# A change to a kernel

A Trainium2 kernel in Tile. Each change is traced through the code before it is run; then its result is given, and at the end why.

## The inputs

From the reference program:

~~~python
D_MODEL = 1024
BATCH = 1
SEQ = 256
DEPTH = 2
D_CONV_A = 512
CONV_A_WIDTH = 3
D_CONV_B = 512
CONV_B_WIDTH = 31
N_HEADS = 16
HEAD_DIM = 64
D_ATTN = N_HEADS * HEAD_DIM
BLOCK_Q = 128
N_GROUPS = 4
EXPERTS_PER_GROUP = 8
N_EXPERTS = N_GROUPS * EXPERTS_PER_GROUP
TOP_K = 2
D_EXPERT = 512
ROW_CHUNK = 256
LN_EPS = 1e-5
DEEPNORM_ALPHA = (2 * DEPTH) ** 0.25
DEEPNORM_BETA = (8 * DEPTH) ** -0.25
N_EVEN = (DEPTH + 1) // 2
N_ODD = DEPTH // 2
D_IN_EVEN = 3 * D_CONV_A + 2 * D_CONV_B
D_MIX_EVEN = D_CONV_A + D_CONV_B
RMS_EPS = 1e-6
ROPE_THETA = 500000.0
SSD_HEAD_DIM = 64
SSD_D_INNER = D_MODEL
SSD_HEADS = SSD_D_INNER // SSD_HEAD_DIM
SSD_GROUPS = 4
SSD_D_STATE = 128
SSD_CONV = 4
SSD_CHUNK = 256
SSD_CONV_DIM = SSD_D_INNER + 2 * SSD_GROUPS * SSD_D_STATE
DIL_PAIRS = ((128, 1), (512, 4), (2048, 16))
DIL_HEAD_DIM = 64
DIL_HEADS_PER_GROUP = 8
DIL_HEADS = DIL_HEADS_PER_GROUP * len(DIL_PAIRS)
DIL_QKV = DIL_HEADS * DIL_HEAD_DIM
MOBA_HEAD_DIM = 64
def setup_inputs(seed=0):
    out = dict(first_inputs(seed))
    for name, value in second_inputs(seed + 1).items():
        if name != "x":
            out[name + "_2"] = value
    return out
def setup_inputs(seed=0):
    import zlib
    import numpy as np
    out = dict(_drawn_inputs(seed))
    spreads = {}
    factors = {'even_conv_b_bias': 3.97,
     'even_norm_b_b': 7.411,
     'router_group_b': 8.0,
     'router_expert_b': 6.291,
     'even_conv_b_2': 6.188,
     'even_q_norm_2': 8.0,
     'even_k_norm_2': 8.0,
     'odd_norm_w_2': 5.751,
     'odd_q_norm_2': 8.0,
     'odd_k_norm_2': 8.0}
    for name, (base, spread) in spreads.items():
        noise = np.random.default_rng([zlib.crc32(name.encode()), seed]).standard_normal(out[name].shape)
        drawn = base * np.exp(spread * noise) if base else spread * noise
        out[name] = jnp.asarray(drawn.astype(out[name].dtype))
    for name, factor in factors.items():
        out[name] = (out[name] * factor).astype(out[name].dtype)
    return out
~~~

## The kernel

This version passes the check below. Parts that the changes do not touch are left out, as marked.

~~~python
from contextlib import ExitStack
import numpy as np
import concourse.bass as bass
import concourse.tile as tile
from concourse import mybir
from concourse.bass import ds
from concourse.masks import make_identity
F32 = mybir.dt.float32
F32R = mybir.dt.float32r
BF = mybir.dt.bfloat16
I32 = mybir.dt.int32
AF = mybir.ActivationFunctionType
OP = mybir.AluOpType
AX = mybir.AxisListType
ENG = mybir.EngineType
T = 256
D = 1024
KD = D // 128
DX = 512
NE = 32
# ... lines 21 to 23 left out
RMS_EPS = 1e-6
NEG = -1e30
SLAB = 2048
def _offsets(parts):
    table, o = {}, 0
    for nm, w in parts:
        table[nm] = (o, w)
# ... lines 31 to 33 left out
SMALL_B = _offsets([("wr", 2 * 8 * 40), ("br", 2), ("lncol", 4 * 16), ("norm_e", 8), ("norm_o", 8), ("ssd_norm", 8), ("cb2", 16),
                    ("cw2", 64), ("qkcol", 4), ("qk16", 64), ("dt_bias", 16), ("a_log", 16), ("d_skip", 8), ("wdt", 128), ("hm", 2),
# ... lines 36 to 40 left out
def _dense_order():
    order = []
    def blocks(name, cols, rows=KD):
        for c in cols:
            for k0 in range(0, rows, 4):
                order.append((name, k0 * 128, c if isinstance(c, list) else [(c, 512)]))
    def pairs(name, rows=KD):
        for k0 in range(0, rows, 4):
            for c in (0, 512):
                order.append((name, k0 * 128, [(c, 512)]))
    blocks("even_w_in", [[(1536, 256), (2048, 256)], [(1792, 256), (2304, 256)], 512, 1024, 0])
# ... lines 52 to 58 stand in the diff
    return order
DENSE = _dense_order()
def kernel_body(tc, A, out, stop=None):
    nc = tc.nc
    st = ExitStack()
    with st:
        _body(tc, nc, A, out, stop, st)
def _body(tc, nc, A, out, stop, st):
    PE, DVE, ACT, POOL, SP = nc.tensor, nc.vector, nc.scalar, nc.gpsimd, nc.sync
    const = st.enter_context(tc.tile_pool(name="const", bufs=1))
    mm_p = st.enter_context(tc.tile_pool(name="mm", bufs=2, space=bass.MemoryType.PSUM))
    tp_p = st.enter_context(tc.tile_pool(name="tp", bufs=2, space=bass.MemoryType.PSUM))
    def pool(name, bufs=1, side=None):
        return tc.tile_pool(name=name, bufs=bufs, reuse_waits="tile", **({"side": side} if side else {}))
    def mm(name="mm"):
        return mm_p.tile([128, 1024], F32, name=name, tag="mm")
    def tp(name="tp", tag="tp"):
        if tag == "tp":
            tag = "tp%d" % (state["tp"] % 2)
            state["tp"] += 1
        return tp_p.tile([128, 512], F32, name=name, tag=tag)
    seq = []
    state = {"tp": 0, "issued": 0, "used": 0}
    tiles = {}
# ... lines 83 to 98 left out
    def issue_ahead(upto=None):
        while state["issued"] < (len(seq) if upto is None else upto):
# ... lines 101 to 105 left out
            t = rings[free[0]][0].tile([128, SLAB], F32, name="slab", tag="slab")
            ap = seq[i]
            v = t.rearrange("p (a f) -> p a f", a=ap.shape[1])
            for a in ((slice(0, 2), slice(2, 4)) if i == 0 else (slice(None),)):
# ... lines 110 to 129 left out
    xn = const.tile([128, 2, D], F32, name="xn")
    smallA = const.tile([128, SMALL_A[1]], F32, name="smallA")
    smallB = const.tile([128, SMALL_B[1]], F32, name="smallB")
    keep = st.enter_context(tc.tile_pool(name="keep", bufs=1))
    def pair(nm, shape=(KD, T)):
        return (keep.tile([128] + list(shape), F32R, name=nm + "h", tag="xh"),
                keep.tile([128] + list(shape), F32R, name=nm + "l", tag="xl"))
# ... lines 137 to 139 left out
    def sm(nm, i=None, n=1):
        t, table = (smallA, SMALL_A[0]) if nm in SMALL_A[0] else (smallB, SMALL_B[0])
        o, w = table[nm]
        return t[:, o:o + w] if i is None else t[:, o + i:o + i + n]
    ident = const.tile([128, 128], F32, name="ident")
    make_identity(nc, ident)
    ones = const.tile([128, 128], F32, name="ones")
    DVE.memset(ones, 1.0)
    diff = const.tile([128, 128], F32, name="diff")
    POOL.iota(diff, pattern=[[1, 128]], base=0, channel_multiplier=-1, allow_small_or_imprecise_dtypes=True)
    iota = const.tile([128, 128], F32, name="iota")
    POOL.iota(iota, pattern=[[1, 128]], base=0, channel_multiplier=0, allow_small_or_imprecise_dtypes=True)
    iom = const.tile([128, 8], F32, name="iom")
    DVE.tensor_scalar(iom, iota[:, 0:8], -8.0, None, op0=OP.add)
    onesb = const.tile([128, 128], BF, name="onesb")
    DVE.memset(onesb, 1.0)
    before = const.tile([128, 128], BF, name="before")
    DVE.tensor_scalar(before, diff, 0.0, None, op0=OP.is_gt)
    beforef = const.tile([128, 128], F32, name="beforef")
# ... lines 159 to 166 stand in the diff
    DVE.memset(epsc[:, 0:1], LN_EPS)
    DVE.memset(epsc[:, 1:2], RMS_EPS)
    def split(ap, hi, lo, scale=None):
        if scale is None:
            ACT.copy(hi, ap)
            DVE.tensor_sub(lo, ap, hi.bitcast(F32))
        else:
            ACT.activation(hi, ap, AF.Copy, scale=scale)
            DVE.scalar_tensor_tensor(lo, ap, scale, hi.bitcast(F32), op0=OP.mult, op1=OP.subtract)
# ... lines 176 to 180 left out
    def silu(dst, x):
        ACT.activation(dst, x, AF.Tanh, scale=0.5)
        DVE.scalar_tensor_tensor(dst, dst, 1.0, x, op0=OP.add, op1=OP.mult)
    def split_half(pool, s, i):
        wh = pool.tile([128, 2, 512], F32R, name="wh", tag="wh", bufs=NSPLIT)
        wl = pool.tile([128, 2, 512], F32R, name="wl", tag="wl", bufs=NSPLIT)
        src = s[:, i * 1024:(i + 1) * 1024].rearrange("p (k f) -> p k f", k=2)
        with tc.high_priority(offset=PRIO):
            i = ACT.copy(wh, src)
            eng = lo_eng.pop(0) if len(lo_eng) > 1 else lo_eng[0]
            j = eng.tensor_tensor(wl, src, wh.bitcast(F32), op=OP.subtract)
        return wh, wl, i, j
    def split_slab(pool):
        pre = state.pop("pre", None)
        s = None if pre else next_slab()
        for i in range(2):
            wh, wl, _, _ = pre[i] if pre else split_half(pool, s, i)
            yield 2 * i, wh, wl
    def block_T(pool, xh, xl, nk=KD):
        ps = mm().rearrange("p (c t) -> p c t", c=4)
        for k0 in range(0, nk, 4):
            for k1, wh, wl in split_slab(pool):
                for c in range(4):
                    for k in range(2):
                        cs = slice(c * 128, (c + 1) * 128)
                        kk = k0 + k1 + k
                        first, last = kk == 0 and c % 2 == 0, kk == nk - 1 and c % 2 == 1
                        PE.matmul(ps[:, c], wh[:, k, cs], xh[:, kk], start=first, stop=False, skip_group_check=True)
                        PE.matmul(ps[:, c], wh[:, k, cs], xl[:, kk], start=False, stop=False, skip_group_check=True)
                        PE.matmul(ps[:, c], wl[:, k, cs], xh[:, kk], start=False, stop=last, skip_group_check=True)
        return ps
    def half_N(pool, xh, xl, ps, k0, first, last, behind={}):
        for k1, wh, wl in split_slab(pool):
            for tt in range(2):
                ts = slice(tt * 128, (tt + 1) * 128)
# ... lines 216 to 224 left out
        ps = [m[:, 0:512], m[:, 512:1024]]
        for k0 in range(0, nk, 4):
# ... lines 227 to 229 left out
    def ln_gb(pool, l, which, rows):
        ACT.dma_start(rows[0:8], A["lnrows"])
        gb = pool.tile([128, 2, D], F32, name="gb", tag="gb", bufs=1)
# ... lines 233 to 240 left out
    def ln_rows(pool, l, which):
        gb = pool.tile([128, 2, D], F32, name="gb", tag="gb", bufs=1)
# ... lines 243 to 246 left out
    def ln_col(l, which, k):
        return (sm("lncol", (2 * which) * 16 + l * 8 + k), sm("lncol", (2 * which + 1) * 16 + l * 8 + k))
# ... lines 249 to 260 left out
        for tt in range(2):
# ... lines 262 to 276 left out
    def small(nm, *shape, dt=F32):
        return rt.tile([128] + list(shape), dt, name=nm)
    def router(l):
# ... lines 280 to 282 left out
        DVE.tensor_tensor(wg, wr, bc(sm("lncol", l * 8, 8)[:, :, None], [128, KD, 40]), op=OP.mult)
# ... lines 284 to 286 left out
        rb = small("rb", 1)
        DVE.tensor_add(rb[0:40], q[0:40, 0:1], sm("br", l)[0:40])
        return wg, rb
    def mix_end(l, pool, xh, xl, m2, gb, xhat, xTm, wg, rb):
# ... lines 291 to 320 left out
        for tt in range(2):
            for h in range(2):
                hs = slice(h * 512, (h + 1) * 512)
                eng = DVE if tt else POOL
# ... lines 325 to 343 left out
        for tt in range(2):
# ... lines 345 to 356 left out
        for tt in range(2):
# ... lines 358 to 370 left out
        for tt in range(2):
# ... lines 372 to 376 left out
        DVE.scalar_tensor_tensor(den, r, 1.0, gs, op0=OP.add, op1=OP.mult)
# ... lines 378 to 382 left out
        for tt in range(2):
# ... lines 384 to 390 left out
        for tt in range(2):
# ... lines 392 to 403 left out
        ctr = small("ctr", 4)
        DVE.memset(ctr[:, 0:1], 0.0)
        return (ends, tot, ctr), last
    def moe(l, lg, xnh, xnl, right):
        with ExitStack() as ms:
# ... lines 409 to 478 left out
            def overflow(ends, tot, ctr):
# ... lines 480 to 483 left out
                with pool("over") as po, tc.For_i(0, nv):
                    i = ctr[:, 0:1]
                    oh = po.tile([128, 3, NE], F32, name="oh", bufs=1)
# ... lines 487 to 503 left out
                    xg, back = gather(128, iota, [bc(r2[:, tt, 0:1], [128, 128]) for tt in range(2)],
                                      [bc(r2[:, tt, 1:2], [128, 128]) for tt in range(2)],
                                      po.tile([128, KD, 128], F32, name="xgo"), po.tile([128, 1, T], F32, name="backo"))
# ... lines 507 to 518 left out
                    DVE.tensor_scalar(ctr[:, 0:1], ctr[:, 0:1], 1.0, None, op0=OP.add)
# ... lines 520 to 531 left out
            for tt in range(2):
                ACT.activation(xn[:, tt], xn[:, tt], AF.Copy, scale=ALPHA)
            overflow(*over)
            for g in range(NE // 4):
                if g == NE // 8:
                    gb = ln_gb(pe, l, 1, pe.tile([128, D], F32, name="lnr"))
# ... lines 538 to 546 left out
            for tt in range(2):
                for h in range(2):
                    PE.matmul(q[tt][h], ident, xn[:, tt, h * 512:(h + 1) * 512], start=True, stop=False)
            y = result(experts(hT, 0, 4))
            xhat = pe.tile([128, 2, D], F32, name="xhat", tag="xg")
            for tt in range(2):
                s = small("bns%d" % tt, 2, 6)
                for h in range(2):
                    PE.matmul(q[tt][h], back[:, 1, tt * 128:(tt + 1) * 128], y[:, h * 512:(h + 1) * 512],
                              start=False, stop=True)
                    DVE.bn_stats(s[:, h], q[tt][h])
                ln_hat(tt, q[tt], s, xhat[:, tt])
        return xhat, gb
    def presplit(pool):
# ... lines 561 to 568 stand in the diff
                for tt in range(2):
# ... lines 570 to 576 stand in the diff
                j = DVE.tensor_scalar(x, src, g, b, op0=OP.mult, op1=OP.add)
                DVE.tensor_sub(xl[:, k0 + k], x, xh[:, k0 + k].bitcast(F32))
                if k0 + k in (1, 3):
                    order(i, pre[k0 // 2][2])
                    order(j, pre[k0 // 2][3])
        for tt in range(2):
# ... lines 583 to 614 stand in the diff
    with pool("p0") as p, pool("p0w", 2) as pw, ExitStack() as es:
        pr = es.enter_context(pool("p0r", side="right"))
        xT = p.tile([128, KD, T], F32, name="xT", tag="xT")
        xh, xl = pair("x")
        xTd = A["xT"]
# ... lines 620 to 629 left out
        for k in range(0, KD, 2):
            split(xT[:, k:k + 2], xh[:, k:k + 2], xl[:, k:k + 2])
        sg = p.tile([128, 4, T], F32, name="sg", tag="sg")
        val = pr.tile([128, 4, T], F32, name="val")
        gpad = pr.tile([128, 4, 30 + T], F32, name="gpad")
# ... lines 635 to 640 stand in the diff
        cb, ya = both[:, 0:4], both[:, 4:8]
        def gates(b):
            ps = block_T(pw, xh, xl)
            c = slice(2 * b, 2 * b + 2)
            ACT.activation(sg[:, c], ps[:, 2:4], AF.Tanh, scale=0.5)
            DVE.scalar_tensor_tensor(gpad[:, c, 30:30 + T], sg[:, c], 1.0, ps[:, 0:2], op0=OP.add, op1=OP.mult)
        def tap(c, j):
            DVE.scalar_tensor_tensor(cb[:, c], gpad[:, c, j:j + T], taps[:, j * 4 + c:j * 4 + c + 1], cb[:, c],
                                     op0=OP.mult, op1=OP.add)
        def taps_of(cs, j0):
            return [lambda c=c, j=j: tap(c, j) for j in range(j0, 31) for c in cs]
        def run(todo, n):
            for f in todo[:n]:
                f()
            del todo[:n]
        gates(0)
        DVE.tensor_scalar(taps, sm("conv_b"), 0.5, None, op0=OP.mult)
        for c in range(2):
            ACT.activation(cb[:, c], gpad[:, c, 0:T], AF.Identity, scale=taps[:, c:c + 1], bias=sm("conv_bias", c))
        for c in range(2):
            for j in range(NDIAG):
                w = taps[:, j * 4 + 2 + c:j * 4 + 3 + c]
                ACT.activation(diag[:, c * NDIAG + j], ident, AF.Copy, scale=w)
        lo_eng[0] = POOL
        todo = taps_of((0, 1), 1)
        run(todo, 26)
        gates(1)
        SP.dma_start(smallB, A["smallB"])
        SP.dma_start(xn, A["x"].rearrange("a (b p) d -> p (a b) d", p=128))
        q = tp()
        for c in range(2):
            for j in range(NDIAG):
                PE.matmul(q[:, c * 256:c * 256 + T], diag[:, c * NDIAG + j], gpad[:, 2 + c, j:j + T],
                          start=c == 0 and j == 0, stop=c == 1 and j == NDIAG - 1, skip_group_check=True)
        for c in range(2):
            ACT.activation(cb[:, 2 + c], q[:, c * 256:c * 256 + T], AF.Identity, bias=sm("conv_bias", 2 + c))
        todo += taps_of((2, 3), NDIAG)
        run(todo, 28)
        ps = block_T(pw, xh, xl)
        ACT.copy(val, ps)
        run(todo, 28)
        ps = block_T(pw, xh, xl)
        DVE.tensor_mul(cpad[:, :, 2:2 + T], val, ps)
        for c in range(4):
            for j in range(3):
                w = sm("conv_a", j * 4 + c)
                if j == 0:
                    ACT.activation(ya[:, c], cpad[:, c, 0:T], AF.Copy, scale=w)
                else:
                    DVE.scalar_tensor_tensor(ya[:, c], cpad[:, c, j:j + T], w, ya[:, c], op0=OP.mult, op1=OP.add)
        run(todo, 15)
        ps = block_T(pw, xh, xl)
# ... lines 693 to 700 left out
        gb = ln_rows(p, 0, 0)
        wg, rb = router(0)
# ... lines 703 to 708 left out
        sq = p.tile([128, 4, T], F32, name="sq", tag="sg")
# ... lines 710 to 715 left out
        rs = p.tile([128, 2], F32, name="rs")
        dg = p.tile([128, 2, 128], F32, name="dg")
        for tt in range(2):
            DVE.tensor_tensor(dg[:, tt], q[:, tt * 128:(tt + 1) * 128], ident, op=OP.mult)
        DVE.tensor_reduce(rs, dg, axis=AX.X, op=OP.add)
        DVE.tensor_scalar(rs, rs, LN_EPS, None, op0=OP.add)
        POOL.tensor_tensor(rs, rs, mhalf[:, 0:2], op=OP.pow)
        for tt in range(2):
# ... lines 724 to 738 left out
        xhat = p.tile([128, 2, D], F32, name="xhat", tag="xT")
# ... lines 740 to 745 left out
    xhat, gb = moe(0, *routed, right)
    with pool("p1w", 2) as pw, ExitStack() as es2, ExitStack() as es:
        lo_eng[:] = [DVE, DVE, POOL, DVE, POOL, DVE]
        pre = presplit(pw)
# ... lines 750 to 755 left out
        qT = p.tile([128, KD, T], F32, name="qT")
        kT = p.tile([128, KD, T], F32, name="kT")
# ... lines 758 to 778 left out
        def weigh(c):
            q = [tp(tag="tp0"), tp(tag="tp0")]
            js = [slice(64 * j, 64 * j + 64) for j in range(2)]
# ... lines 782 to 803 left out
        def mix(c):
            q = tp(tag="tp1")
            hs = [slice(128 * c + 64 * j, 128 * c + 64 * j + 64) for j in range(2)]
            js = [slice(64 * j, 64 * j + 64) for j in range(2)]
# ... lines 808 to 816 left out
        gb = ln_rows(pg, 1, 0)
        wg, rb = router(1)
        for b in range(2):
            ps = block_N(pw, xh, xl)
            for tt in range(2):
                ACT.copy(v[:, tt, b * 512:(b + 1) * 512], ps[tt])
        oh, ol = pair("o")
# ... lines 824 to 834 left out
        for b in range(2):
            half_N(pw, oh, ol, [m2[tt][:, b * 512:(b + 1) * 512] for tt in range(2)], 0, True, False)
        xhat = p.tile([128, 2, D], F32, name="xhat")
        routed = mix_end(1, pw, oh, ol, m2, gb, xhat,
                         lambda tt: p.tile([128, KD, 128], F32, name="xTm0") if tt == 0 else
                         pw.tile([128, KD, 128], F32, name="xTm", tag="wh", bufs=NSPLIT), wg, rb)
    if stop == "ln_mix1":
        return finish(xn)
    xhat, gb = moe(1, *routed, right)
    close_ring("B")
    def qk_tables(pool, which):
        tabs = []
        for i in range(2):
            wcol = pool.tile([128, 1], F32, name="wcol%d" % i)
            DVE.tensor_mul(wcol, sm("qkcol", 2 * which + i), sm("hm", 0))
            DVE.tensor_add(wcol, wcol, sm("hm", 1))
# ... lines 851 to 854 left out
            w16 = sm("qk16", (2 * which + i) * 16, 16)
            for tt in range(2):
                for h in range(2):
                    d = slice(8 * h, 8 * h + 8)
                    DVE.tensor_mul(cw[:, tt, d], sm("cos", 8 * tt, 8), w16[:, d])
                    DVE.tensor_mul(sw[:, tt, d], sm("sin", 8 * tt, 8), w16[:, d])
            tabs.append((wcol, cw, sw))
        return tabs
    def qk_block(pool, ps, tab, dst, b):
# ... lines 864 to 877 stand in the diff
            POOL.tensor_tensor(rb, n[:, :, 0:16], sw[:, tt, None, :].to_broadcast([128, 8, 16]), op=OP.mult)
            POOL.tensor_tensor(n[:, :, 0:8], ra[:, :, 0:8], rb[:, :, 8:16], op=OP.subtract)
            POOL.tensor_tensor(n[:, :, 8:16], ra[:, :, 8:16], rb[:, :, 0:8], op=OP.add)
            q = tp()
            for c in range(4):
                PE.transpose(q[:, c * 128:(c + 1) * 128], n[:, 2 * c:2 * c + 2].rearrange("p h d -> p (h d)"), ident)
            ACT.activation(dst[:, 4 * b:4 * b + 4, tt * 128:(tt + 1) * 128], q.rearrange("p (c t) -> p c t", c=4),
                           AF.Copy, scale=wcol)
    QC = ((0, slice(0, 128)), (1, slice(128, 384)))
    def softmax(pool, groups, masks, qT, kT, c, j):
        ng = len(groups)
        js = slice(64 * j, 64 * j + 64)
        sc = pool.tile([128, ng, 384], F32, name="sc", tag="sc", bufs=NSC)
        mx = pool.tile([128, 2, 4], F32, name="mx", tag="mx", bufs=3)
        for g, cc in enumerate(groups):
            q = tp(tag="tp0")
            PE.matmul(q[:, 0:128], qT[js, cc, 0:128], kT[js, cc, 0:128], start=True, stop=True)
            PE.matmul(q[:, 128:384], qT[js, cc, 128:256], kT[js, cc, 0:256], start=True, stop=True)
            for tt, cs in QC:
                DVE.tensor_tensor_reduce(sc[:, g, cs], q[:, cs], masks[:, g, cs], scale=1.0, scalar=-3e38,
                                         op0=OP.add, op1=OP.max, accum_out=mx[:, tt, g:g + 1])
        nm = pool.tile([128, 2], F32, name="nm", tag="nm", bufs=3)
        den = pool.tile([128, 2], F32, name="den", tag="den", bufs=3)
        DVE.tensor_reduce(nm, mx[:, :, 0:ng], axis=AX.X, op=OP.max, negate=True)
        for tt, cs in QC:
            ACT.activation(sc[:, :, cs], sc[:, :, cs], AF.Exp, bias=nm[:, tt:tt + 1], accum_out=den[:, tt:tt + 1])
        DVE.reciprocal(den, den)
# ... lines 905 to 922 stand in the diff
        split(o, hi, lo)
    NSC = 3
    def distances(pool):
        tmp = pool.tile([128, 5, 384], F32, name="tmp", tag="wide")
        dd = tmp[:, 0].bitcast(I32)
        POOL.iota(dd[:, 0:128], pattern=[[-1, 128]], base=0, channel_multiplier=1)
        POOL.iota(dd[:, 128:384], pattern=[[-1, 256]], base=128, channel_multiplier=1)
        df = tmp[:, 1]
        DVE.tensor_copy(df, dd)
# ... lines 932 to 939 stand in the diff
            return finish(xn)
        p = es.enter_context(pool("p2"))
        tabs = qk_tables(p, 0)
        xb = p.tile([128, 16, 3 + T], F32, name="xb", tag="xb")
        POOL.memset(xb[:, :, 0:3], 0.0)
        for b in range(4):
# ... lines 946 to 952 stand in the diff
                    DVE.scalar_tensor_tensor(cv, xb[:, ct, j:j + T], sm("cw2", 16 * j + ct), cv, op0=OP.mult, op1=OP.add)
                silu(xb[:, ct, 3:3 + T], cv)
        def xbc(ct, t0=0, t1=T):
# ... lines 956 to 963 stand in the diff
            ts = slice(tt * 128, (tt + 1) * 128)
            d = q[:, 16 * tt:16 * tt + 16]
            for k in range(KD):
                PE.matmul(d, hh[:, k, ts], wdh[:, k], start=k == 0, stop=False)
                PE.matmul(d, hh[:, k, ts], wdl[:, k], start=False, stop=False)
                PE.matmul(d, hl[:, k, ts], wdh[:, k], start=False, stop=k == KD - 1)
        dt = p.tile([128, 2, 16], F32, name="dt")
# ... lines 971 to 978 stand in the diff
        DVE.scalar_tensor_tensor(dt, dt, 0.0, da, op0=OP.max, op1=OP.add)
        ACT.activation(al, sm("a_log"), AF.Exp)
        DVE.scalar_tensor_tensor(da, dt, -1.0, al[:, None, :].to_broadcast([128, 2, 16]), op0=OP.mult, op1=OP.mult)
        q = tp()
        PE.matmul(q[:, 0:16], upto, da[:, 0], start=True, stop=True)
        PE.matmul(q[:, 16:32], ones, da[:, 0], start=True, stop=False)
        PE.matmul(q[:, 16:32], upto, da[:, 1], start=False, stop=True)
        DVE.tensor_copy(acs, q[:, 0:32].rearrange("p (a h) -> p a h", a=2))
# ... lines 987 to 993 stand in the diff
        hskip = p.tile([128, 8], F32, name="hskip")
        DVE.tensor_scalar(hskip, sm("d_skip"), 0.5, None, op0=OP.mult)
        xdt = p.tile([128, 2, D], F32, name="xdt", tag="wide")
        for tt in range(2):
            for b in range(2):
                q = tp()
                for c in range(4):
                    PE.transpose(q[:, c * 128:(c + 1) * 128], xbc(4 * b + c, tt * 128, (tt + 1) * 128), ident)
# ... lines 1002 to 1008 stand in the diff
        cbm = p.tile([128, 4, 384], F32, name="cbm", tag="cbm")
        for g in range(4):
            q = tp()
            PE.matmul(q[:, 0:256], xbc(8 + g, 0, 128), xbc(12 + g), start=True, stop=True)
# ... lines 1013 to 1021 stand in the diff
                h = 2 * c + j
                q = tp(tag="tp0")
                PE.matmul(q[:, 0:T], ident[0:16, h:h + 1].to_broadcast([16, 128]), acT[0:16, :], start=True, stop=True)
                DVE.tensor_scalar(m[:, j, 0:256], q[:, 0:256], acs[:, 0, h:h + 1], 0.0, op0=OP.subtract, op1=OP.min)
                DVE.tensor_scalar(m[:, j, 256:384], q[:, 128:256], acs[:, 1, h:h + 1], 0.0, op0=OP.subtract, op1=OP.min)
            ACT.activation(m, m, AF.Exp)
            POOL.tensor_tensor(m, m, cbm[:, c // 2, None, :].to_broadcast([128, 2, 384]), op=OP.mult)
            q = tp(tag="tp1")
            for j in range(2):
                hs = slice(128 * c + 64 * j, 128 * c + 64 * j + 64)
# ... lines 1032 to 1053 stand in the diff
            mi = tmp[:, 2].bitcast(I32)
            mf = tmp[:, 3]
            ca = tmp[:, 4]
            DVE.tensor_scalar(ca, df, 0.0, None, op0=OP.is_ge)
            for g in range(3):
# ... lines 1059 to 1061 left out
                    DVE.tensor_scalar(mi, dd, 3 if g == 1 else 15, None, op0=OP.bitwise_and)
                    DVE.tensor_copy(mf, mi)
                    DVE.tensor_scalar(mf, mf, 0.0, None, op0=OP.is_equal)
                DVE.tensor_mul(mf, mf, ca)
                DVE.tensor_scalar(masks[:, g], mf, 1.0, -NEG, op0=OP.subtract, op1=OP.mult)
# ... lines 1067 to 1073 stand in the diff
                for f in todo[:2]:
                    f()
# ... lines 1076 to 1124 stand in the diff
        DVE.tensor_scalar(masks[:, 0], df, 0.0, NEG, op0=OP.is_lt, op1=OP.mult)
        qT = p.tile([128, KD, T], F32, name="qT")
        kT = p.tile([128, KD, T], F32, name="kT")
        for b in range(2):
            qk_block(pw, block_N(pw, hh, hl), tabs[0], qT, b)
            qk_block(pw, block_N(pw, hh, hl), tabs[1], kT, b)
        v = p.tile([128, 2, D], F32, name="v")
# ... lines 1132 to 1163 stand in the diff
        def each(tt):
            for h in range(2):
                o = slice(h * 512, (h + 1) * 512)
                DVE.tensor_add(xn[:, tt, o], xn[:, tt, o], m2[tt][:, o])
                SP.dma_start(out[0, tt * 128:(tt + 1) * 128, o], xn[:, tt, o])
        tail_N(pw, oh, ol, 4, m2, each)
_BIG = ['x', 'expert_w_up', 'expert_w_down']
_OUTS = [((1, 256, 1024), 'float32')]
def _layout(inputs):
    f = np.float32
    I = {k: np.asarray(v) for k, v in inputs.items()}
# ... lines 1175 to 1183 left out
    wr = np.concatenate([I["router_group_w"], np.zeros((2, D, 4), f), I["router_expert_w"]], -1)
    br = np.concatenate([I["router_group_b"], np.full((2, 4), -3e38, f), I["router_expert_b"], np.zeros((2, 88), f)], -1)
    qk = [I[n][0] for n in ("even_q_norm_2", "even_k_norm_2", "odd_q_norm_2", "odd_k_norm_2")]
    parts = {
# ... lines 1188 to 1190 left out
        "lncol": np.concatenate([cols(I[n]) for n in ("ln_mix_g", "ln_mix_b", "ln_ffn_g", "ln_ffn_b")], 1),
        "norm_e": cols(I["even_norm_w_2"]), "norm_o": cols(I["odd_norm_w_2"]),
        "ssd_norm": cols(I["even_ssd_norm_w_2"]), "cb2": cols(I["even_conv_b_2"]),
# ... lines 1194 to 1196 left out
        "dt_bias": rows(I["even_dt_bias_2"]), "a_log": rows(I["even_a_log_2"]),
        "d_skip": np.repeat(I["even_d_skip_2"][0].reshape(8, 2).T, 64, 0),
        "wdt": I["even_w_in_2"][0][:, 3072:3088].reshape(KD, 128, 16).transpose(1, 0, 2).reshape(128, -1),
# ... lines 1200 to 1204 left out
    for i, (name, r, pieces) in enumerate(DENSE):
# ... lines 1206 to 1209 left out
    for nm, (table, width) in (("smallA", SMALL_A), ("smallB", SMALL_B)):
# ... lines 1211 to 1231 left out
~~~

## The check

Each version is built for the chip and then run in the instruction-level simulator with its race detector on. The run must end, and the outputs must be finite and agree with the reference within bounds. A version can fail by a data race, a semaphore race, a deadlock, NaN or inf, wrong values, a read of memory that it has not written, or a refusal by the build. The simulator fills memory that was never written with NaN and refuses most reads of bytes that still belong to an earlier tile. Tile gives a tile its slot at its first write; tiles of one tag take their slots in the order in which the code first writes them, while other ready work may be reordered; a deadlock over slots is found when the kernel is built. The race detector takes semaphore waits and drains, with what follows from them, as order. Queue order serves between TensorE's matmuls and transposes, except in the row-tile case below; on another engine it does not order a compute instruction's write after an earlier compute instruction's read, whatever the distance. It also counts as data races, when nothing orders them, two engines on one PSUM bank and 32-partition quadrant, reads included; two matmuls from different row tiles of one tiling mode into one bank and quadrant; and two Pool instructions in which different Q7 cores both read or both write the same 16 partitions, the cores being counted from each operand's start partition. A wait on an engine's compute instruction covers its earlier compute instructions. Most reads of SBUF or PSUM bytes last written under another tensor's name are refused, padding included.

## Change 1, to the kernel above

~~~diff
--- before.py
+++ after.py
@@ -52,7 +52,7 @@
     pairs("even_w_out")
     blocks("odd_w_qkv", range(0, 3072, 512))
     pairs("odd_w_o")
-    blocks("even_w_in_2", [1024, 1536, 2048, 2560, 0, 512] + [3088 + 512 * i for i in range(10)])
+    blocks("even_w_in_2", [1024, 1536, 2048, 2560] + [3088 + 512 * i for i in range(10)] + [0, 512])
     pairs("even_w_out_2", 12)
     blocks("odd_w_in_2", [0, 1024, 512, 1536, 2048, 3072, 2560, 3584])
     pairs("odd_w_out_2")
@@ -159,8 +159,6 @@
     DVE.tensor_scalar(beforef, diff, 0.0, None, op0=OP.is_gt)
     upto = const.tile([128, 128], F32, name="upto")
     DVE.tensor_scalar(upto, diff, 0.0, None, op0=OP.is_ge)
-    oned = const.tile([128, 128], F32, name="oned")
-    DVE.memset(oned, 1.0 / 512)
     mhalf = const.tile([128, 16], F32, name="mhalf")
     POOL.memset(mhalf, -0.5)
     epsc = const.tile([128, 2], F32, name="epsc")
@@ -561,8 +559,12 @@
         slab = next_slab()
         state["pre"] = [split_half(pool, slab, i) for i in range(2)]
         return state["pre"]
-    def scale_T(pool, l, xhat, gb, pre):
+    def scale_T(pool, l, xhat, gb, pre, weights=None):
         xh, xl = pair("x")
+        if weights:
+            gw = small("gw", 2, 8)
+            for i in range(2):
+                DVE.tensor_mul(gw[:, i], sm("lncol", (2 + i) * 16 + l * 8, 8), sm(weights))
         for k0 in range(0, KD, 2):
             t = tp()
             for k in range(2):
@@ -570,7 +572,7 @@
                     PE.transpose(t[:, k * 256 + tt * 128:k * 256 + (tt + 1) * 128],
                                  xhat[:, tt, (k0 + k) * 128:(k0 + k + 1) * 128], ident)
             for k in range(2):
-                g, b = ln_col(l, 1, k0 + k)
+                g, b = [gw[:, i, k0 + k:k0 + k + 1] for i in range(2)] if weights else ln_col(l, 1, k0 + k)
                 src = t[:, k * 256:(k + 1) * 256]
                 i = ACT.activation(xh[:, k0 + k], src, AF.Identity, scale=g, bias=b)
                 x = pool.tile([128, T], F32, name="x", tag="x")
@@ -583,32 +585,34 @@
             POOL.tensor_tensor(xn[:, tt], xhat[:, tt], gb[:, 0], op=OP.mult)
             POOL.tensor_tensor(xn[:, tt], xn[:, tt], gb[:, 1], op=OP.add)
         return xh, xl
-    def scale_rms(xhat, gb):
-        for tt in range(2):
-            for h in range(2):
-                hs = slice(h * 512, (h + 1) * 512)
-                DVE.tensor_mul(xn[:, tt, hs], xhat[:, tt, hs], gb[:, 0, hs])
-                eng = DVE if tt else POOL
-                eng.tensor_tensor(xn[:, tt, hs], xn[:, tt, hs], gb[:, 1, hs], op=OP.add)
-        h, l = pair("h")
-        for tt in range(2):
-            rms_turn(tt, xhat, h, l, "norm_e")
-        return h, l
-    def rms_turn(tt, hs, hh, hl, nm):
-        ss = small("ss%d" % tt, 2)
+    rs = small("rs", 2)
+    def rms_root(tt, scratch):
+        ss = small("ss%d" % tt, 1)
+        ACT.activation(scratch, xn[:, tt], AF.Square, accum_out=ss)
+        DVE.tensor_scalar(ss, ss, 1.0 / D, RMS_EPS, op0=OP.mult, op1=OP.add)
+        POOL.tensor_tensor(rs[:, tt:tt + 1], ss, mhalf[:, 0:1], op=OP.pow)
+    def roots(pool):
+        rb = pool.tile([128, T], F32, name="rb")
+        dg = pool.tile([128, 2, 128], F32, name="dg", tag="sc", bufs=NSC)
+        for tt in range(2):
+            DVE.tensor_scalar(dg[:, tt], ident, rs[:, tt:tt + 1], None, op0=OP.mult)
+        q = tp()
+        PE.matmul(q[:, 0:T], ones, dg.rearrange("p a t -> p (a t)"), start=True, stop=True)
+        ACT.copy(rb, q[:, 0:T])
+        return rb
+    def turn(tt, hh, hl, nm):
         ts = slice(tt * 128, (tt + 1) * 128)
-        ACT.activation(hs[:, tt], xn[:, tt], AF.Square, accum_out=ss[:, 0:1])
-        DVE.tensor_scalar(ss[:, 1:2], ss[:, 0:1], 1.0 / D, RMS_EPS, op0=OP.mult, op1=OP.add)
-        POOL.tensor_tensor(ss[:, 1:2], ss[:, 1:2], mhalf[:, 0:1], op=OP.pow)
-        for k0 in (0, 4):
-            DVE.tensor_scalar(hs[:, tt, k0 * 128:(k0 + 4) * 128], xn[:, tt, k0 * 128:(k0 + 4) * 128], ss[:, 1:2], None,
-                              op0=OP.mult)
         for k0 in (0, 4):
             p = tp()
             for k in range(4):
-                PE.transpose(p[:, k * 128:(k + 1) * 128], hs[:, tt, (k0 + k) * 128:(k0 + k + 1) * 128], ident)
+                PE.transpose(p[:, k * 128:(k + 1) * 128], xn[:, tt, (k0 + k) * 128:(k0 + k + 1) * 128], ident)
             for k in range(4):
                 split(p[:, k * 128:(k + 1) * 128], hh[:, k0 + k, ts], hl[:, k0 + k, ts], scale=sm(nm, k0 + k))
+    def silu_rows(pool, d, ps, rb):
+        DVE.tensor_tensor(d, ps, rb[:, None, :].to_broadcast([128, 2, T]), op=OP.mult)
+        t = pool.tile([128, 2, T], F32, name="th", tag="sq")
+        ACT.activation(t, d, AF.Tanh, scale=0.5)
+        DVE.scalar_tensor_tensor(d, t, 1.0, d, op0=OP.add, op1=OP.mult)
     def finish(src):
         for tt in range(2):
             SP.dma_start(out[0, tt * 128:(tt + 1) * 128, :], src[:, tt])
@@ -635,6 +639,8 @@
         cpad = pr.tile([128, 4, 2 + T], F32, name="cpad")
         POOL.memset(gpad[:, :, 0:30], 0.0)
         POOL.memset(cpad[:, :, 0:2], 0.0)
+        oned = p.tile([128, 128], F32, name="oned")
+        POOL.memset(oned, 1.0 / 512)
         taps = p.tile([128, 124], F32, name="taps")
         diag = p.tile([128, 2 * NDIAG, 128], F32, name="diag", tag="gb")
         both = p.tile([128, 8, T], F32, name="both", tag="xT")
@@ -864,14 +870,14 @@
         wcol, cw, sw = tab
         for tt in range(2):
             sq = pool.tile([128, 512], F32, name="sq", tag="sq")
-            ACT.activation(sq, ps[tt], AF.Square)
+            ACT.activation(sq, ps[tt], AF.Square, scale=rs[:, tt:tt + 1])
             r = pool.tile([128, 8], F32, name="r", tag="r")
             DVE.tensor_reduce(r, sq.rearrange("p (h d) -> p h d", d=64), axis=AX.X, op=OP.add)
             DVE.tensor_scalar(r, r, 1.0 / 64, RMS_EPS, op0=OP.mult, op1=OP.add)
             POOL.tensor_tensor(r, r, mhalf[:, 0:8], op=OP.pow)
             n = pool.tile([128, 8, 64], F32, name="n", tag="n")
-            DVE.tensor_tensor(n, ps[tt].rearrange("p (h d) -> p h d", d=64),
-                              r[:, :, None].to_broadcast([128, 8, 64]), op=OP.mult)
+            DVE.scalar_tensor_tensor(n, ps[tt].rearrange("p (h d) -> p h d", d=64), rs[:, tt:tt + 1],
+                                     r[:, :, None].to_broadcast([128, 8, 64]), op0=OP.mult, op1=OP.mult)
             ra = pool.tile([128, 8, 16], F32, name="ra", tag="ra")
             rb = pool.tile([128, 8, 16], F32, name="rb", tag="rb")
             POOL.tensor_tensor(ra, n[:, :, 0:16], cw[:, tt, None, :].to_broadcast([128, 8, 16]), op=OP.mult)
@@ -905,18 +911,21 @@
         for tt, cs in QC:
             DVE.tensor_scalar(sc[:, :, cs], sc[:, :, cs], den[:, tt:tt + 1], None, op0=OP.mult)
         return sc
-    def weighted(pool, groups, sc, v, po, j):
-        js = slice(64 * j, 64 * j + 64)
+    def weighted(pool, groups, sc, v, po):
+        js = [slice(64 * j, 64 * j + 64) for j in range(2)]
         for g, cc in enumerate(groups):
-            q = tp(tag="tp1")
-            for i in range(3):
-                PE.transpose(q[:, i * 128:(i + 1) * 128], sc[:, g, i * 128:(i + 1) * 128], ident)
-            pT = pool.tile([128, 384], F32, name="pT", tag="pT", bufs=2)
-            ACT.copy(pT, q[:, 0:384])
-            hs = slice(128 * cc + 64 * j, 128 * cc + 64 * j + 64)
-            PE.matmul(po[js, 0:256], v[:, 0, hs], pT[:, 0:256], start=g == 0, stop=False, skip_group_check=True)
-            PE.matmul(po[js, 128:256], v[:, 1, hs], pT[:, 256:384], start=False, stop=g == len(groups) - 1,
-                      skip_group_check=True)
+            pT = pool.tile([128, 2, 384], F32, name="pT", tag="pT", bufs=2)
+            for j in range(2):
+                q = tp(tag="tp%d" % j)
+                for i in range(3):
+                    PE.transpose(q[:, i * 128:(i + 1) * 128], sc[j][:, g, i * 128:(i + 1) * 128], ident)
+                ACT.copy(pT[:, j], q[:, 0:384])
+            hs = [slice(128 * cc + 64 * j, 128 * cc + 64 * j + 64) for j in range(2)]
+            for j in range(2):
+                PE.matmul(po[js[j], 0:256], v[:, 0, hs[j]], pT[:, j, 0:256], start=g == 0, stop=False, skip_group_check=True)
+            for j in range(2):
+                PE.matmul(po[js[j], 128:256], v[:, 1, hs[j]], pT[:, j, 256:384], start=False, stop=g == len(groups) - 1,
+                          skip_group_check=True)
     def gated(pool, po, gate, hi, lo):
         o = pool.tile([128, T], F32, name="o", tag="cv")
         DVE.scalar_tensor_tensor(o, gate, 0.5, po[:, 0:T], op0=OP.mult, op1=OP.mult)
@@ -932,8 +941,11 @@
         return dd, df, tmp
     with ExitStack() as es:
         pw = es.enter_context(pool("p2w", 2))
-        presplit(pw)
-        hh, hl = scale_rms(xhat, gb)
+        pre = presplit(pw)
+        hh, hl = scale_T(pw, 1, xhat, gb, pre, "norm_e")
+        for tt in range(2):
+            rms_root(tt, xhat[:, tt])
+        rb = roots(pw)
         right.close()
         close_ring("C")
         if stop == "ln_ffn1":
@@ -946,7 +958,7 @@
             ps = block_T(pw, hh, hl)
             for c in range(4):
                 ct = 4 * b + c
-                ACT.copy(xb[:, ct, 3:3 + T], ps[:, c])
+                DVE.tensor_mul(xb[:, ct, 3:3 + T], ps[:, c], rb)
                 cv = pw.tile([128, T], F32, name="cv", tag="cv")
                 DVE.tensor_scalar(cv, xb[:, ct, 0:T], sm("cw2", ct), sm("cb2", ct), op0=OP.mult, op1=OP.add)
                 for j in range(1, 4):
@@ -956,8 +968,8 @@
             return xb[:, ct, 3 + t0:3 + t1]
         o, _ = SMALL_B[0]["wdt"]
         wdt = smallB[:, o:o + 128]
-        wdh = p.tile([128, KD, 16], F32R, name="wdh")
-        wdl = p.tile([128, KD, 16], F32R, name="wdl")
+        wdh = pw.tile([128, KD, 16], F32R, name="wdh", tag="ra")
+        wdl = pw.tile([128, KD, 16], F32R, name="wdl", tag="rb")
         split(wdt.rearrange("p (k f) -> p k f", k=KD), wdh, wdl)
         q = tp()
         for tt in range(2):
@@ -971,8 +983,9 @@
         da = p.tile([128, 2, 16], F32, name="da")
         acs = p.tile([128, 2, 16], F32, name="acs")
         al = p.tile([128, 16], F32, name="al")
-        DVE.tensor_add(dt, q[:, 0:32].rearrange("p (a h) -> p a h", a=2),
-                       sm("dt_bias")[:, None, :].to_broadcast([128, 2, 16]))
+        for tt in range(2):
+            DVE.scalar_tensor_tensor(dt[:, tt], q[:, 16 * tt:16 * tt + 16], rs[:, tt:tt + 1], sm("dt_bias"),
+                                     op0=OP.mult, op1=OP.add)
         ACT.activation(da, dt, AF.Abs)
         ACT.activation(da, da, AF.Exp, scale=-1.0)
         ACT.activation(da, da, AF.Ln, bias=1.0)
@@ -987,7 +1000,7 @@
         q = tp()
         for tt in range(2):
             PE.transpose(q[0:16, tt * 128:(tt + 1) * 128], acs[:, tt], ident)
-        acT = p.tile([128, T], F32, name="acT")
+        acT = p.tile([128, T], F32, name="acT", tag="rq")
         DVE.tensor_copy(acT[0:16, :], q[0:16, 0:T])
         hdt = p.tile([128, 2, 16], F32, name="hdt")
         DVE.tensor_scalar(hdt, dt, 0.5, None, op0=OP.mult)
@@ -1002,7 +1015,7 @@
                 DVE.tensor_tensor(xdt[:, tt, b * 512:(b + 1) * 512].rearrange("p (h d) -> p h d", d=64),
                                   q.rearrange("p (h d) -> p h d", d=64),
                                   hdt[:, tt, 8 * b:8 * b + 8, None].to_broadcast([128, 8, 64]), op=OP.mult)
-        m01 = p.tile([128, 384], F32, name="m01")
+        m01 = pw.tile([128, 384], F32, name="m01", tag="sc", bufs=NSC)
         DVE.tensor_scalar(m01[:, 0:128], upto, 0.25, None, op0=OP.mult)
         DVE.memset(m01[:, 128:256], 0.25)
         DVE.tensor_copy(m01[:, 256:384], m01[:, 0:128])
@@ -1013,9 +1026,6 @@
             PE.matmul(q[:, 256:384], xbc(8 + g, 128, 256), xbc(12 + g, 128, 256), start=True, stop=True)
             DVE.tensor_mul(cbm[:, g], q[:, 0:384], m01)
         yT = p.tile([128, KD, T], F32, name="yT")
-        for b in range(2):
-            ps = block_T(pw, hh, hl)
-            silu(yT[:, 4 * b:4 * b + 4], ps)
         def scan(c):
             m = pw.tile([128, 2, 384], F32, name="m", tag="sc", bufs=NSC)
             for j in range(2):
@@ -1032,22 +1042,25 @@
                 js = slice(64 * j, 64 * j + 64)
                 PE.matmul(q[js, 0:256], xdt[:, 0, hs], m[:, j, 0:256], start=True, stop=False, skip_group_check=True)
                 PE.matmul(q[js, 128:256], xdt[:, 1, hs], m[:, j, 256:384], start=False, stop=True, skip_group_check=True)
-            y = pw.tile([128, T], F32, name="y", tag="cv")
-            DVE.scalar_tensor_tensor(y, xbc(c), hskip[:, c:c + 1], q[:, 0:T], op0=OP.mult, op1=OP.add)
-            DVE.scalar_tensor_tensor(yT[:, c], yT[:, c], 0.5, y, op0=OP.mult, op1=OP.mult)
-        def scan_norm():
-            rstd = p.tile([128, 4, T], F32, name="rstd", tag="wide")
-            for c in range(KD):
-                if c % 2:
-                    sq = pw.tile([128, 2, T], F32, name="sq", tag="sq")
-                    ACT.activation(sq, yT[:, c - 1:c + 1], AF.Square)
-                    q = tp()
-                    PE.matmul(q[:, 0:T], ones, sq[:, 0], start=True, stop=False)
-                    PE.matmul(q[:, 0:T], ones, sq[:, 1], start=False, stop=True)
-                    ACT.activation(rstd[:, c // 2], q[:, 0:T], AF.Ln, scale=1.0 / 256, bias=epsc[:, 1:2])
+            DVE.scalar_tensor_tensor(yT[:, c], xbc(c), hskip[:, c:c + 1], q[:, 0:T], op0=OP.mult, op1=OP.add)
+        def scan_gate(b):
+            ps = block_T(pw, hh, hl)
+            y = yT[:, 4 * b:4 * b + 4]
+            for c in (0, 2):
+                z = p.tile([128, 2, T], F32, name="z", tag="zz")
+                silu_rows(pw, z, ps[:, c:c + 2], rb)
+                DVE.scalar_tensor_tensor(y[:, c:c + 2], z, 0.5, y[:, c:c + 2], op0=OP.mult, op1=OP.mult)
+            rstd = p.tile([128, 2, T], F32, name="rstd", tag="rq")
+            q = tp()
+            for i in range(2):
+                sq = pw.tile([128, 2, T], F32, name="sq", tag="sq")
+                ACT.activation(sq, y[:, 2 * i:2 * i + 2], AF.Square)
+                for j in range(2):
+                    PE.matmul(q[:, i * T:(i + 1) * T], ones, sq[:, j], start=i + j == 0, stop=i + j == 2, skip_group_check=True)
+            ACT.activation(rstd, q.rearrange("p (a t) -> p a t", a=2), AF.Ln, scale=1.0 / 256, bias=epsc[:, 1:2])
             ACT.activation(rstd, rstd, AF.Exp, scale=-0.5)
-            for c in range(KD):
-                DVE.scalar_tensor_tensor(yT[:, c], yT[:, c], sm("ssd_norm", c), rstd[:, c // 2], op0=OP.mult, op1=OP.mult)
+            for c in range(4):
+                DVE.scalar_tensor_tensor(y[:, c], y[:, c], sm("ssd_norm", 4 * b + c), rstd[:, c // 2], op0=OP.mult, op1=OP.mult)
         def make_masks():
             dd, df, tmp = distances(p)
             masks = p.tile([128, 3, 384], F32, name="masks", tag="cbm")
@@ -1067,7 +1080,7 @@
             return masks
         qT = p.tile([128, 12, T], F32, name="qT")
         kT = p.tile([128, 12, T], F32, name="kT")
-        todo = [lambda c=c: scan(c) for c in range(KD)] + [scan_norm]
+        todo = [lambda c=c: scan(c) for c in range(KD)]
         for i, dst in enumerate((qT, kT)):
             for b in range(3):
                 qk_block(pw, block_N(pw, hh, hl), tabs[i], dst, b)
@@ -1076,49 +1089,54 @@
                 todo = todo[2:]
         masks = make_masks()
         v = p.tile([128, 2, 1536], F32, name="v", tag="xb")
-        oh = p.tile([128, 4, T], F32R, name="oh")
-        ol = p.tile([128, 4, T], F32R, name="ol")
-        heads = [(c, j) for c in range(4) for j in range(2)]
+        o = p.tile([128, 2, 4, T], F32R, name="o", tag="wide")
+        oh, ol = o[:, 0], o[:, 1]
         scs = {}
-        def first(n):
-            c, j = heads[n]
-            scs[n] = softmax(pw, [c, 4 + c, 8 + c], masks, qT, kT, c, j)
-        first(0)
+        todo = [(c, j) for c in range(4) for j in range(2)]
+        def ahead(n):
+            for c, j in todo[:n]:
+                scs[c, j] = softmax(pw, [c, 4 + c, 8 + c], masks, qT, kT, c, j)
+            del todo[:n]
+        def attend(c):
+            po = tp(tag="tp1")
+            weighted(pw, [c, 4 + c, 8 + c], [scs[c, j] for j in range(2)], v, po)
+            gated(pw, po, gt[:, c], oh[:, c], ol[:, c])
         for b in range(3):
             ps = block_N(pw, hh, hl)
             for tt in range(2):
-                ACT.copy(v[:, tt, b * 512:(b + 1) * 512], ps[tt])
-            if b < 2:
-                first(1 + b)
-        gt = p.tile([128, 4, T], F32, name="gt", tag="wide")
+                ACT.activation(v[:, tt, b * 512:(b + 1) * 512], ps[tt], AF.Copy, scale=rs[:, tt:tt + 1])
+            ahead(1)
+        gt = p.tile([128, 4, T], F32, name="gt")
         ps = block_T(pw, hh, hl)
-        silu(gt, ps)
+        for c in (0, 2):
+            silu_rows(pw, gt[:, c:c + 2], ps[:, c:c + 2], rb)
+        for b in range(2):
+            attend(b)
+            ahead(2)
+            scan_gate(b)
+        attend(2)
+        ahead(1)
         yh, yl = pair("y")
         for k in range(0, KD, 2):
             split(yT[:, k:k + 2], yh[:, k:k + 2], yl[:, k:k + 2])
-        for n, (c, j) in enumerate(heads):
-            if j == 0:
-                po = tp(tag="tp1")
-            weighted(pw, [c, 4 + c, 8 + c], scs[n], v, po, j)
-            if n + 3 < 8:
-                first(n + 3)
-            if j == 1:
-                gated(pw, po, gt[:, c], oh[:, c], ol[:, c])
+        attend(3)
         m2 = [mm(), mm()]
         for k0 in (0, 4):
             for b in range(2):
                 half_N(pw, yh, yl, [m2[tt][:, b * 512:(b + 1) * 512] for tt in range(2)], k0, k0 == 0, False)
-        hs = p.tile([128, 2, D], F32, name="hs", tag="wide")
         hh, hl = pair("h")
         def each(tt):
             for h in range(2):
                 o = slice(h * 512, (h + 1) * 512)
                 DVE.tensor_add(xn[:, tt, o], xn[:, tt, o], m2[tt][:, o])
-            rms_turn(tt, hs, hh, hl, "norm_o")
+            turn(tt, hh, hl, "norm_o")
+            rms_root(tt, p.tile([128, D], F32, name="hs", tag="cbm"))
         tail_N(pw, oh, ol, 0, m2, each)
     if stop == "p2":
         return finish(xn)
     with pool("p3") as p, pool("p3w", 2) as pw:
+        NSC = 8
+        rb = roots(pw)
         tabs = qk_tables(p, 1)
         dd, df, tmp = distances(p)
         masks = p.tile([128, 1, 384], F32, name="masks")
@@ -1132,32 +1150,25 @@
         gt = p.tile([128, KD, T], F32, name="gt")
         oh = p.tile([128, KD, T], F32R, name="oh")
         ol = p.tile([128, KD, T], F32R, name="ol")
-        heads = [(c, j) for c in range(KD) for j in range(2)]
+        todo = [(c, j) for c in range(KD) for j in range(2)]
         scs = {}
-        po = {}
-        def first(n):
-            c, j = heads[n]
-            scs[n] = softmax(pw, [c], masks, qT, kT, c, j)
-        def second(n):
-            c, j = heads[n]
-            if j == 0:
-                po[c] = tp(tag="tp1")
-            weighted(pw, [c], scs[n], v, po[c], j)
-            if j == 1:
-                gated(pw, po[c], gt[:, c], oh[:, c], ol[:, c])
-        NSC = 8
-        for n in range(4):
-            first(n)
+        def ahead(n):
+            for c, j in todo[:n]:
+                scs[c, j] = softmax(pw, [c], masks, qT, kT, c, j)
+            del todo[:n]
+        ahead(4)
         for b in range(2):
             ps = block_N(pw, hh, hl)
             for tt in range(2):
-                ACT.copy(v[:, tt, b * 512:(b + 1) * 512], ps[tt])
+                ACT.activation(v[:, tt, b * 512:(b + 1) * 512], ps[tt], AF.Copy, scale=rs[:, tt:tt + 1])
             ps = block_T(pw, hh, hl)
-            silu(gt[:, 4 * b:4 * b + 4], ps)
-            for n in range(8 * b, 8 * b + 8):
-                second(n)
-                if n + 4 < 16:
-                    first(n + 4)
+            for c in (0, 2):
+                silu_rows(pw, gt[:, 4 * b + c:4 * b + c + 2], ps[:, c:c + 2], rb)
+            for c in range(4 * b, 4 * b + 4):
+                po = tp(tag="tp1")
+                weighted(pw, [c], [scs[c, j] for j in range(2)], v, po)
+                gated(pw, po, gt[:, c], oh[:, c], ol[:, c])
+                ahead(2)
         m2 = [mm(), mm()]
         for b in range(2):
             half_N(pw, oh, ol, [m2[tt][:, b * 512:(b + 1) * 512] for tt in range(2)], 0, True, False)
~~~

### Trace

1. The hunks in order.
- `DENSE`: the columns 0 and 512 of `even_w_in_2` move behind the ten blocks at 3088.
- The const tile `oned` goes and returns in `p0`, filled by POOL.
- `scale_T` gains `weights` and a tile `gw` from `small`.
- `scale_rms` and `rms_turn` go. New are `rs = small("rs", 2)`, `rms_root`, `roots`, `turn`, `silu_rows`.
- `qk_block` scales by `rs`.
- `weighted` does two heads; `pT` is [128, 2, 384], q on `tp0`/`tp1`.
- p2: `scale_T`, `rms_root`, `rb = roots(pw)`; `xb` multiplied by `rb`; `wdh`/`wdl` on tags `ra`/`rb`; `acT` on `rq`; `m01` on `sc`; `scan_gate`; `o` on `wide`; `hs` on `cbm`.
- p3: `roots`, `ahead`, scaled `v` and gates.

2. Does the slab order match use? p2 consumes four `xb` blocks, six from `qk_block`, three for `v`, one for `gt`, then `scan_gate(0)` and `scan_gate(1)`. The list gives 1024..2560, ten from 3088, then 0 and 512: 4 + 10 + 2. They agree.

3. Is `gw` right? `ln_col(l, 1, k)` reads columns 2*16 + 8l + k and 3*16 + 8l + k. The new rows are `(2 + i) * 16 + l * 8`, 8 wide, times the 8 columns of `norm_e`. So `hh` holds (g x + b) times the norm weight, without the root. The root comes back through `rb` along tokens in the free dimension and through `rs` along tokens on partitions. `ones` against `ident` scaled by `rs` gives each token's root on all partitions. The algebra holds.

4. Which tile is `rs` when `rms_root` runs? The new line `rs = small("rs", 2)` stands at the level of `_body`. `rms_root` and `roots` do not assign the name, so each looks it up in `_body` at call time. Further down, inside `with pool("p0") as p`, stands the untouched line `rs = p.tile([128, 2], F32, name="rs")`. A `with` block makes no scope. That line is at the same indentation as `gb = ln_rows(p, 0, 0)` and `xhat = p.tile(...)`, so it is a statement of `_body`, not of a nested def. It rebinds the very variable that the closures hold.
Before the change the name had no other user, so the rebinding was harmless. Now the order is: `rs` = tile of `rt`; p0 runs, `rs` = tile of p0's `p`; p0 exits; `moe(0)`, p1 and `moe(1)` run; then p2 calls `rms_root`. The shape is [128, 2] both times, so the indices `rs[:, tt:tt + 1]` complain of nothing. The tile from `small` is never written.

5. What follows from that late access? First trip, tt = 0 in p2: `POOL.tensor_tensor(rs[:, tt:tt + 1], ss, mhalf[:, 0:1], op=OP.pow)` writes p0's `rs`, whose pool closed two stages earlier. `roots`, `qk_block`, `dt` and `v` then read it, and `each` in p2 writes it again for p3.
The pools are made with `reuse_waits="tile"`, so a later pool's tile over the same bytes waits for the release of the tile before it. In Tile a tile's release depends on all its accessors, and those now include the p2 and p3 instructions. A tile of `moe` or p1 that lies over those bytes waits for `rms_root` in p2. But `rms_root` reads `xn`, which `scale_T` computes from `xhat`, the result of `moe(1, *routed, right)`, which needs p1 and `moe(0)`. That closes a cycle: the later tile waits for the release of `rs`, the release for p2, p2 for the later tile.

6. Must a later tile cover the bytes? The addresses are not printed, and the width of `pe` is in lines left out. p0's `p` also holds tiles such as `xT` and `both` of 8 KiB each, and the space after p0 is handed to the p1 and p2 pools, with `qT`, `kT` and more. Cover is very likely. If the builder instead lets the tile go at pool exit, the late write lands in another tile's bytes and the read fails or the values break; a refusal at the access is a third way. The printed lines show no route by which the stale tile stays valid, short of bytes nobody reuses.

7. Does the tag `rb` starve? `roots` makes `rb` with name `rb` and no tag, so its default tag is `rb`, the tag of `wdl` and of the `rb` in `qk_block`, with two slots in `p2w`. The first is held until `silu_rows` in `scan_gate(1)`. `wdl` takes the second and frees it after the `dt` matmuls; each `qk_block` tile then takes and frees that one. With slots drawn from a free pool one suffices; with strict rotation it would block. Tile allocates from free slots, so this costs overlap only.

8. Do `sc` slots suffice with `NSC` = 3? `ahead(1)` three times leaves (0,0), (0,1), (1,0). `attend(0)` frees two, `ahead(2)` adds (1,1), (2,0). After `attend(1)`: (2,0), plus (2,1), (3,0). After `attend(2)`: (3,0), plus (3,1). Never above three. `dg`, `m01` and `m` are earlier and finished. In p3 at most four live of eight.

9. PSUM: in `attend` the first `tp1` write is the j = 1 transpose, then `po`; later q's use the slot beside `po`, each freed by its `ACT.copy`. In `scan_gate` only i + j = 0 starts. The Trainium skill's PSUM page says a first matmul clears the bits of the whole 2 KiB bank, so columns 256..511 are overwritten at i = 1, j = 0 and added at j = 1. Sound.

10. The other reused tags: `acT` is last read by `scan(7)`, before `rstd` on `rq`. `xdt`, then `tmp`, then `o` follow each other on `wide`. `hs` follows `masks` on `cbm` after the last softmax. Each hand-over runs forwards. The operands of the new DVE forms take at most one PSUM input each, and GpSimd gets only SBUF.

11. Weighing: the rebinding of `rs` is certain from the printed Python; its form depends on the release rule. By that rule, late accessors hold back the release on which earlier stages wait, a cycle found at build. That ranks first; a stale-bytes read and a build refusal are the alternatives. The forecast is a deadlock.

Verdict before the run: it deadlocks (chance of passing: 5 in 100).

### Result

The version deadlocked.

~~~text
DeadlockException: Deadlock detected!
Tile ctr_4395 (needed by I-4396, InstMemset from kernel.py::403) is waiting for a slot of tag 'ctr' (without tag= or offset=, a tile's tag is its name) of pool 'keep' (bufs=1); all of that tag's slots are held by ctr_1310.
Tile slab_1545 (needed by I-1546, InstDMACopy from kernel.py::110) is waiting for a slot of tag 'slab' (without tag= or offset=, a tile's tag is its name) of pool 'ringB' (bufs=6); all of that tag's slots are held by slab_548, slab_636, slab_694, slab_781, slab_839, slab_918.
Tile slab_1581 (needed by I-1582, InstDMACopy from kernel.py::110) is waiting for a slot of tag 'slab' (without tag= or offset=, a tile's tag is its name) of pool 'ringC' (bufs=4); all of that tag's slots are held by slab_920, slab_922, slab_924, slab_926.
Tile slab_1605 (needed by I-1606, InstDMACopy from kernel.py::110) is waiting for a slot of tag 'slab' (without tag= or offset=, a tile's tag is its name) of pool 'ringA' (bufs=4); all of that tag's slots are held by slab_1030, slab_1067, slab_1069, slab_1368.
If the tiles on a line above must be live at the same time, raise bufs= for their tag or give some of them another tag.
  line 1239, in kernel: with _tile.TileContext(nc, schedule_with_timeline_sim=True) as tc:
~~~

## Trying a fix

Step 4 found it: p0 rebinds `rs`, so p2 writes a closed pool's tile. Likely this stalls `moe(0)`: `ctr_1310` keeps tag 'ctr' of pool 'keep' (bufs=1) from `ctr_4395`, and ringA, ringB and ringC stop behind it. Bind `rs` in p2; left-out p0 lines likely read theirs.

~~~diff
--- before.py
+++ after.py
@@ -586,5 +586,4 @@
             POOL.tensor_tensor(xn[:, tt], xn[:, tt], gb[:, 1], op=OP.add)
         return xh, xl
-    rs = small("rs", 2)
     def rms_root(tt, scratch):
         ss = small("ss%d" % tt, 1)
@@ -943,4 +942,5 @@
         pw = es.enter_context(pool("p2w", 2))
         pre = presplit(pw)
+        rs = small("rs", 2)
         hh, hl = scale_T(pw, 1, xhat, gb, pre, "norm_e")
         for tt in range(2):
~~~

`rs` is bound before the first `rms_root`, after the p0 statement, and the printed p2 and p3 lines do not rebind it, so every closure reads the long-lived tile and p0's tile is released in p0. No bytes are added. Remaining risks are a fault that the deadlock hid, such as the two slots of tag `rb`, or the reused tags `wide` and `cbm`; the printed orders for these hold, so a pass is likely. Chance of passing: 80 in 100.

The patched version passed the check.

The pass confirms that binding `rs` in p2 clears the deadlock, and that no further fault was hidden behind it for the check; the patched version was not run on a chip. The patch cures the fault, adds no order and keeps the whole change. Renaming the long-lived tile at every printed use would do as well. That left-out p0 lines read p0's `rs` stays a guess, as does the exact chain through `moe(0)`.

## Why change 1 failed

Two rules decide the case. In Python, a `with` block opens no scope, and a nested function looks up an enclosing name when it is called. In Tile, a tile's release depends on all its accessors, so late accessors hold bytes for which earlier stages wait. Before the change p0's `rs` was safe, because no printed closure used the name. Which tile waits for its bytes is not shown.

On a chip. The build stops while the instructions are being ordered, so no program exists and nothing reaches a chip.

The trace in hindsight. Step 4 decided it, with steps 5 and 6: the rebinding of `rs`, then the late accessors that hold back a release.

The counts of steps 2 and 8 recount right: 4 + 10 + 2 blocks, and at most three `sc` tiles live in p2 during attention.

Step 6 guessed that a later tile covers the bytes, as addresses are not printed; the deadlock, and the pass once the late accesses were gone, make that likely. Step 7 guessed that slots are taken from a free pool; the patched version keeps the same `rb` tags, so that doubt is settled for the build. The lines of steps 8 to 10 are likewise unchanged in it and passed.

To carry over. When a change adds a variable that nested functions read later, search the rest of the enclosing function, `with` blocks included, for another assignment to that name before the calls; here it sent late accesses to a tile of a closed pool.
